# A change to a kernel

A Trainium2 kernel in Tile. Each change is traced through the code before it is run; then its result is given, and at the end why.

## The inputs

From the reference program:

~~~python
D_MODEL = 1024
BATCH = 1
SEQ = 256
DEPTH = 2
GRID_W = 64
CTX_LEN = 256
N_HEADS = 16
HEAD_DIM = D_MODEL // N_HEADS
NA_ROWS = 8
NA_COLS = 16
CONV_WIDTH = 3
FFN_HIDDEN = -(-8 * D_MODEL // (3 * 256)) * 256
EPS = 1e-6
NEG_INF = -1e30
N_MIXERS = 2
N_A = (DEPTH + 1) // 2
N_B = DEPTH // 2
A_HEADS = 4
A_DQK = D_MODEL // 8
A_DV = D_MODEL // 4
A_CHUNK = 64
A_TOK = 2 * A_HEADS * A_DQK + 2 * A_HEADS * A_DV + 2 * A_HEADS
B_HEADS = 16
B_KV_HEADS = 2
B_GROUP = B_HEADS // B_KV_HEADS
B_HD = D_MODEL // 16
B_WINDOW = 128
B_BLOCK = 128
B_TOK = (B_HEADS + 2 * B_KV_HEADS) * B_HD
ROT_DIM = B_HD // 4
ROPE_THETA = 500000.0
N_MEM = 256
M_HEADS = 4
M_HD = D_MODEL // 8
M_Q = M_HEADS * M_HD
A_IN = A_TOK + M_Q
B_IN = B_TOK + M_Q
A_OUT = A_HEADS * A_DV + M_Q
B_OUT = B_HEADS * B_HD + M_Q
D_FF = 256 * ((8 * D_MODEL // 3 + 255) // 256)
_drawn_inputs = setup_inputs
def setup_inputs(seed=0):
    out = dict(first_inputs(seed))
    for name, value in second_inputs(seed + 1).items():
        if name != "x":
            out[name + "_2"] = value
    return out
def setup_inputs(seed=0):
    import zlib
    import numpy as np
    out = dict(_drawn_inputs(seed))
    spreads = {}
    factors = {'attn_q_norm': 8.0,
     'attn_k_norm': 8.0,
     'attn_rpb': 8.0,
     'mem_norm_g_2': 8.0,
     'ffn1_norm_g_2': 4.127,
     'ffn2_norm_g_2': 4.383,
     'xa_q_norm_g_2': 8.0,
     'xa_k_norm_g_2': 8.0,
     'a_h_norm_g_2': 5.836,
     'b_q_norm_g_2': 24.637,
     'b_k_norm_g_2': 27.769,
     'b_sinks_2': 64.0}
    for name, (base, spread) in spreads.items():
        noise = np.random.default_rng([zlib.crc32(name.encode()), seed]).standard_normal(out[name].shape)
        drawn = base * np.exp(spread * noise) if base else spread * noise
        out[name] = __import__('jax').numpy.asarray(drawn.astype(out[name].dtype))
    for name, factor in factors.items():
        out[name] = (out[name] * factor).astype(out[name].dtype)
    return out
~~~

## The kernel

This version passes the check below. Parts that the changes do not touch are left out, as marked.

~~~python
from contextlib import ExitStack
from itertools import chain
import concourse.bass as bass
import concourse.tile as tile
from concourse import mybir
F32 = mybir.dt.float32
F32R = mybir.dt.float32r
I32 = mybir.dt.int32
AF = mybir.ActivationFunctionType
ALU = mybir.AluOpType
AX = mybir.AxisListType
PSUM = bass.MemoryType.PSUM
P = 128
D = 1024
KB = D // P
T = 256
HID = 2816
HB = HID // P
EPS = 1e-6
NEG = -1e30
RSQRT_SEED = float(0x5F3759DF)
TWO_PI = (6.28125, 0.0019350051879882812, 3.019916050561733e-07)
INV_2PI = 0.15915494309189535
W16 = None
def _two16():
    import math
    w = math.remainder(65536.0, 2.0 * math.pi)
    w1 = math.floor(w * 64.0) / 64.0
    w2 = math.floor((w - w1) * 16384.0) / 16384.0
    return w1, w2, w - w1 - w2
PCOLS = {}
# ... lines 32 to 45 left out
NPACK = _pack_layout()
CCOLS = {
# ... lines 48 to 50 left out
NCONST = 660
class WeightStream:
    UNIT = 1024
    def __init__(self, net, es, specs, raw_bufs, split_bufs, ahead):
        self.nc = net.nc
        self.specs = specs
        self.ahead = ahead
        self.raw_bufs = raw_bufs
        self.raw_pool = es.enter_context(net.tc.tile_pool(name="wraw", bufs=raw_bufs))
        self.split_pool = es.enter_context(net.tc.tile_pool(name="wsplit", bufs=split_bufs))
        self.loaded = 0
        self.split = 0
        self.used = 0
        self.raw = []
        self.ready = []
    def load(self, upto):
        while self.loaded < min(upto, len(self.specs)):
            ap, nk, ncol, _ = self.specs[self.loaded]
            raw = self.raw_pool.tile([P, self.UNIT], F32, name="wraw", tag="raw")
            self.nc.sync.dma_start(raw[:, : nk * ncol].rearrange("p (k c) -> p k c", k=nk), ap)
            self.raw.append((raw, nk, ncol))
            self.loaded += 1
    def _split(self):
# ... lines 74 to 79 left out
        else:
            hi = self.split_pool.tile([P, self.UNIT], F32R, name="whi", tag="hi")
            lo = self.split_pool.tile([P, self.UNIT], F32R, name="wlo", tag="lo")
# ... lines 83 to 86 left out
    def take(self):
        while self.split < len(self.specs) and self.split <= self.used + self.ahead:
            self._split()
        self.used += 1
        return self.ready.pop(0)
def wspec(w, k0, nk, c0, ncol, raw=False):
    return (w[k0 * P : (k0 + nk) * P, c0 : c0 + ncol].rearrange("(k p) c -> p k c", p=P), nk, ncol, raw)
def cols_units(w, c0, ncol, kblocks, raw=False):
    step = WeightStream.UNIT // ncol
    out = []
    i = 0
    while i < len(kblocks):
        n = 1
        while n < step and i + n < len(kblocks) and kblocks[i + n] == kblocks[i] + n:
            n += 1
        out.append(wspec(w, kblocks[i], n, c0, ncol, raw))
        i += n
    return out
MIX_PARTS = {"a": ([8, 9, 10, 11], [0, 1, 2, 3], [4, 5], [6, 7]), "b": ([8, 9, 10, 11], [0, 1, 2, 3], [4, 5], [6, 7])}
FFN0_PARTS = [(0, 12), (12, 22)]
def ada_units(w, j, raw):
    return cols_units(w, j * 512, 512, list(range(8)), raw)
def mix_units(w, parts):
    s = []
    for ks in parts:
        ncol = WeightStream.UNIT // len(ks)
        for c0 in range(0, D, ncol):
            s += cols_units(w, c0, ncol, ks)
    return s
def ffn_units(w_in, w_out, parts):
    s = []
    for b0, b1 in parts:
        for g in range(b0 // 2, b1 // 2):
            s += cols_units(w_in, g * 256, 256, list(range(8)))
            s += cols_units(w_in, HID + g * 256, 256, list(range(8)))
        for j in range(4):
            s += cols_units(w_out, j * 256, 256, list(range(b0, b1)))
    return s
class Net:
    def __init__(self, tc, a, out, es):
# ... lines 127 to 132 left out
        self.cp = es.enter_context(tc.tile_pool(name="const", bufs=1))
        self.tp = es.enter_context(tc.tile_pool(name="tmp", bufs=8))
        self.rp = es.enter_context(tc.tile_pool(name="rows", bufs=2))
        self.sp = es.enter_context(tc.tile_pool(name="small", bufs=2))
        self.psum = es.enter_context(ExitStack())
        self.banks(5, 3)
        self.pk = self.cp.tile([P, NPACK], F32, name="pk")
        self.kc = self.cp.tile([P, NCONST], F32, name="kc")
        nc.sync.dma_start(self.pk, a["pack"])
        nc.sync.dma_start(self.kc, a["consts"])
        self.ident = self.k("ident")
        self.ones = self.cp.tile([P, P], F32, name="ones")
        nc.vector.memset(self.ones, 1.0)
        self.mean = self.cp.tile([P, P], F32, name="mean")
        nc.vector.memset(self.mean, 1.0 / D)
        self.ones_r = self.cp.tile([P, P], F32R, name="ones_r")
        nc.scalar.copy(self.ones_r, self.ones)
        self.X = self.cp.tile([P, KB, T], F32, name="X")
        self.mod = self.cp.tile([P, 2, 48, 2], F32, name="mod")
        self.modA = self.cp.tile([P, 4, KB, 2], F32, name="modA")
    def banks(self, nmain, naux):
        self.psum.close()
        pool = self.tc.tile_pool
        self.pm = self.psum.enter_context(pool(name="pm", bufs=nmain, space=PSUM, reuse_waits="tile"))
        self.pa = self.psum.enter_context(pool(name="pa", bufs=naux, space=PSUM, reuse_waits="tile"))
    def p(self, name):
        lo, hi = PCOLS[name]
        return self.pk[:, lo:hi]
    def k(self, name):
        lo, hi = CCOLS[name]
        return self.kc[:, lo:hi]
    def tmp(self):
        return self.tp.tile([P, 512], F32, name="t", tag="t")
    def small(self, n, tag):
        return self.sp.tile([P, n], F32, name=tag, tag=tag)
    def main_bank(self):
        return self.pm.tile([P, 512], F32, name="pm", tag="pm")
    def aux_bank(self):
        return self.pa.tile([P, 512], F32, name="pa", tag="pa")
    def mm3(self, ps, ah, al, bh, bl, first, last):
        mm = self.nc.tensor.matmul
        mm(ps, ah, bh, start=first, stop=False)
        mm(ps, ah, bl, start=False, stop=False)
        mm(ps, al, bh, start=False, stop=last)
    def split(self, hi, lo, src, scale=None):
        nc = self.nc
        if scale is None:
            nc.scalar.copy(hi, src)
            nc.vector.tensor_tensor(lo, src, hi.bitcast(F32), ALU.subtract)
        else:
            nc.scalar.activation(hi, src, AF.Copy, scale=scale)
            nc.vector.scalar_tensor_tensor(lo, src, scale, hi.bitcast(F32), ALU.mult, ALU.subtract)
    def newton_exp(self, y, a):
        nc = self.nc
        n = a.shape[-1]
        g, t = self.tmp()[:, :n], self.tmp()[:, :n]
        nc.scalar.activation(t, a, AF.Ln)
        nc.scalar.activation(g, t, AF.Exp, scale=-0.5)
        nc.vector.scalar_tensor_tensor(t, g, -0.5, g, ALU.mult, ALU.mult)
        nc.vector.tensor_tensor(t, t, a, ALU.mult)
        nc.vector.scalar_tensor_tensor(y, t, 1.5, g, ALU.add, ALU.mult)
    def newton(self, y, a, tag):
        nc = self.nc
        n = a.shape[-1]
        if n > 64:
            g, t = self.tmp()[:, :n], self.tmp()[:, :n]
        else:
            g, t = self.small(n, tag + "_g"), self.small(n, tag + "_t")
        nc.vector.tensor_scalar(g.bitcast(I32), a.bitcast(I32), -0.5, RSQRT_SEED, ALU.mult, ALU.add)
        for i in range(3):
            nc.vector.scalar_tensor_tensor(t, g, -0.5, g, ALU.mult, ALU.mult)
            nc.vector.tensor_tensor(t, t, a, ALU.mult)
            nc.vector.scalar_tensor_tensor(y if i == 2 else g, t, 1.5, g, ALU.add, ALU.mult)
    def wstat(self, pss, xh, xl, kblocks):
        done = 0
        while done < len(kblocks):
            unit = self.ws.take()
            self.wstat_unit(unit, pss, xh, xl, kblocks, done)
            done += unit[2]
    def wstat_unit(self, unit, pss, xh, xl, kblocks, done):
        hi, lo, nk, ncol = unit
        for c in range(ncol // P):
            cs = slice(c * P, (c + 1) * P)
            for kk in range(nk):
                kb = kblocks[done + kk]
                self.mm3(pss[c], hi[:, kk, cs], lo[:, kk, cs], xh[:, kb, :], xl[:, kb, :],
                         done + kk == 0, done + kk == len(kblocks) - 1)
    def xstat_steps(self, bank, tiles, xh, xl, units):
        for i, t in enumerate(tiles):
            ts = slice(t * P, (t + 1) * P)
            ps = bank[:, i * T : (i + 1) * T]
            for kb in range(KB):
                hi, lo, _, _ = units[kb // 4]
                self.mm3(ps, xh[:, kb, ts], xl[:, kb, ts], hi[:, kb % 4, :], lo[:, kb % 4, :], kb == 0, kb == KB - 1)
            yield 2.6
    def take2(self):
        return [self.ws.take(), self.ws.take()]
    def xstat(self, bank, xh, xl):
        for _ in self.xstat_steps(bank, range(2), xh, xl, self.take2()):
            pass
    def partial(self, kblocks, yh, yl, evac):
        j = 0
        while j < KB // 2:
            unit = self.ws.take()
            nk, ncol = unit[2:]
            banks = [self.main_bank() for _ in range(ncol // T)]
            self.wstat_unit(unit, [b[:, c * T : (c + 1) * T] for b in banks for c in range(2)], yh, yl, kblocks, 0)
            for b in banks:
                evac(j, b)
                j += 1
            yield nk * ncol * 0.0025
    def squares(self, src, acc):
        nc = self.nc
        sq = self.tmp()
        n = src.shape[-1] if len(src.shape) == 2 else src.shape[1] * src.shape[2]
        v = sq[:, :n]
        nc.scalar.activation(v if len(src.shape) == 2 else v.rearrange("p (a t) -> p a t", a=src.shape[1]), src, AF.Square)
        new = self.rp.tile([P, 512], F32, name="acc", tag="acc")
        if acc is None:
            nc.vector.tensor_copy(new[:, :n], v)
        else:
            nc.vector.tensor_tensor(new[:, :n], acc[:, :n], v, ALU.add)
        return new
    def rstd_cols(self, accs, ntile, tag):
        nc = self.nc
        ps = self.aux_bank()
        for t in range(ntile):
            for i, acc in enumerate(accs):
                nc.tensor.matmul(ps[:, t : t + 1], acc[:, t * P : (t + 1) * P], self.mean[:, 0:1],
                                 start=i == 0, stop=i == len(accs) - 1)
        m = self.small(4, "rc_m")
        nc.vector.tensor_scalar(m[:, :ntile], ps[:, :ntile], EPS, None, ALU.add)
        r = self.small(4, tag)
        self.newton(r[:, :ntile], m[:, :ntile], "rc")
        return r
    def rows_from_cols(self, r, ntile):
        nc = self.nc
        dg = self.tmp()
        for t in range(ntile):
            nc.vector.tensor_scalar(dg[:, t * P : (t + 1) * P], self.ident, r[:, t : t + 1], None, ALU.mult)
        ps = self.aux_bank()
        nc.tensor.matmul(ps[:, : ntile * P], self.ones, dg[:, : ntile * P], start=True, stop=True)
        return ps
    def rstd_rows(self, acc):
        nc = self.nc
        ps = self.aux_bank()
        nc.tensor.matmul(ps[:, :T], self.mean, acc[:, :T], start=True, stop=False)
        nc.tensor.matmul(ps[:, :T], self.mean, acc[:, T:], start=False, stop=True)
        m = self.tmp()[:, :T]
        nc.vector.tensor_scalar(m, ps[:, :T], EPS, None, ALU.add)
        R = self.rp.tile([P, 2, T], F32, name="R", tag="R", bufs=1)
        self.newton(R[:, 0, :], m, "rr")
        nc.vector.tensor_copy(R[:, 1, :], R[:, 0, :])
        return R
    def gained(self, j, gain, xh, xl, acc):
        for kb in (2 * j, 2 * j + 1):
            self.split(xh[:, kb, :], xl[:, kb, :], self.X[:, kb, :], gain[:, kb : kb + 1])
        return self.squares(self.X[:, 2 * j : 2 * j + 2, :], acc)
    def ada_start(self):
        nc = self.nc
        sil = self.sil = self.cp.tile([P, 16], F32, name="sil")
        self.ada_pending = []
        nc.scalar.activation(sil, self.pk[:, 0:16], AF.Silu)
        self.c4 = self.cp.tile([P, KB, 4], F32R, name="c4")
        for v in range(2):
            s = sil[:, 8 * v : 8 * v + 8]
            self.split(self.c4[:, :, 2 * v], self.c4[:, :, 2 * v + 1], s)
    def ada_fast(self, layer, j):
        nc = self.nc
        ps = self.aux_bank()
        done = 0
        while done < KB:
            hi, lo, nk, _ = self.ws.take()
            for kk in range(nk):
                kb = done + kk
                nc.tensor.matmul(ps[0:4, :], self.c4[:, kb, :], hi[:, kk, :], start=kb == 0, stop=False)
                nc.tensor.matmul(ps[0:4, :], self.c4[:, kb, :], lo[:, kk, :], start=False, stop=kb == KB - 1)
            done += nk
        row = self.tmp()
        nc.scalar.copy(row[0:4, :], ps[0:4, :])
        yield
        pt = self.aux_bank()
        for b in range(4):
            nc.tensor.transpose(pt[:, 4 * b : 4 * b + 4], row[0:4, b * P : (b + 1) * P], self.ident[0:4, 0:4])
        m = self.mod[:, layer, 4 * j : 4 * j + 4, :]
        bias = self.p(f"b_ada{layer}")[:, 4 * j : 4 * j + 4, None].to_broadcast([P, 4, 2])
        col = self.small(16, "ada_col")
        nc.vector.tensor_copy(col, pt[:, :16])
        cv = col.rearrange("p (b v s) -> p b v s", b=4, v=2)
        nc.vector.tensor_tensor(m, cv[:, :, :, 0], cv[:, :, :, 1], ALU.add)
        nc.vector.tensor_tensor(m, m, bias, ALU.add)
    def ada_slow(self, layer, j, vecs):
        nc = self.nc
        accs = [self.adap.tile([P, 512], F32, name="ada_acc", tag=f"acc{v}") for v in range(vecs)]
        done = 0
        while done < KB:
            w, _, nk, _ = self.ws.take()
            for kk in range(nk):
                kb = done + kk
                for v in range(vecs):
                    c = self.sil[:, 8 * v + kb : 8 * v + kb + 1]
                    if kb == 0:
                        nc.vector.tensor_scalar(accs[v], w[:, kk, :], c, None, ALU.mult)
                    else:
                        nc.vector.scalar_tensor_tensor(accs[v], w[:, kk, :], c, accs[v], ALU.mult, ALU.add)
            done += nk
        yield
        pt = self.aux_bank()
        for b in range(4):
            for v in range(vecs):
                c = vecs * b + v
                nc.tensor.matmul(pt[:, c : c + 1], accs[v][:, b * P : (b + 1) * P], self.ones[:, 0:1], start=True, stop=True)
        bias = self.p(f"b_ada{layer}")[:, 4 * j : 4 * j + 4, None].to_broadcast([P, 4, vecs])
        nc.vector.tensor_tensor(self.mod[:, layer, 4 * j : 4 * j + 4, 0:vecs], pt[:, : 4 * vecs].rearrange("p (b v) -> p b v", b=4), bias, ALU.add)
    def ada_at(self, *at):
        self.ada_pending = [g for g in self.ada_pending if next(g, WAIT) is None]
        for layer, j in ADA_AT.get(at, []):
            g = self.ada_fast(layer, j) if (layer, j) in ADA_PE else self.ada_slow(layer, j, ada_vecs(layer, j))
            next(g)
            self.ada_pending.append(g)
    def ada_flush(self):
        for g in self.ada_pending:
            for _ in g:
                pass
        self.ada_pending = []
    def mod_scale(self, layer, which, half):
        nv = 2 - layer * which
        hs = slice(4 * half, 4 * half + 4)
        g = self.p(("norm_mix" if which == 0 else "norm_ffn") + str(layer))[:, hs, None].to_broadcast([P, 4, nv])
        sc = self.mod[:, layer, (3 * which + 1) * 8 + 4 * half : (3 * which + 1) * 8 + 4 * half + 4, 0:nv]
        self.nc.vector.scalar_tensor_tensor(self.modA[:, 2 * layer + which, hs, 0:nv], sc, 1.0, g, ALU.add, ALU.mult)
    def mvec(self, layer, piece, kb, v):
        return self.mod[:, layer, piece * 8 + kb, v : v + 1]
    def row_stats(self, accs, keep=None):
        r = self.rstd_cols(accs, 2, "rcol")
        R = self.rows_from_cols(r, 2)[:, :T]
        if keep is not None:
            self.nc.scalar.copy(keep, R)
            return keep
        return R
    def modulate(self, layer, which, v, src, R, blocks, xh, xl):
        nc = self.nc
        a = self.modA[:, 2 * layer + which, :, :]
        i = 0
        while i < len(blocks):
            n = 1 if i < 2 else 2
            kb = blocks[i]
            t = self.tmp()[:, : n * T].rearrange("p (k t) -> p k t", k=n)
            nc.vector.tensor_tensor(t, src[:, kb : kb + n, :], R[:, None, :].to_broadcast([P, n, T]), ALU.mult)
            for c in range(n):
                nc.scalar.activation(t[:, c, :], t[:, c, :], AF.Identity, bias=self.mvec(layer, 3 * which, kb + c, v),
                                     scale=a[:, kb + c, v : v + 1])
            self.split(xh[:, kb : kb + n, :], xl[:, kb : kb + n, :], t)
            i += n
    def gated_add(self, layer, piece, kb, v, dst, ps):
        self.nc.vector.scalar_tensor_tensor(dst[:, kb, :], ps, self.mvec(layer, piece, kb, v), dst[:, kb, :], ALU.mult, ALU.add)
    def block_squares(self, src, kb, accs):
        nc = self.nc
        sq = self.tmp()[:, :T]
        nc.scalar.activation(sq, src[:, kb, :], AF.Square)
        if not accs:
            return [sq]
        if kb == KB - 1:
            return accs + [sq]
        new = self.rp.tile([P, 512], F32, name="acc1", tag="acc")[:, :T]
        nc.vector.tensor_tensor(new, accs[0], sq, ALU.add)
        return [new]
    def ffn(self, xh, xl, sh, sl, n, parts, rows, evac, between=None):
        nc = self.nc
        R = None
        first = True
        k8 = list(range(8))
        for part, (b0, b1) in enumerate(parts):
            for g in range(b0 // 2, b1 // 2):
# ... lines 407 to 413 left out
                if n == 512 and first:
                    units = [self.ws.take() for _ in range(4)]
                    for v in range(2):
                        vs = slice(v * T, (v + 1) * T)
                        for i, dst in enumerate((gate, up)):
                            for h in range(2):
                                self.wstat_unit(units[2 * i + h], [d[:, vs] for d in dst], xh[:, :, vs], xl[:, :, vs], k8, 4 * h)
                else:
                    self.wstat(gate, xh, xl, k8)
                    self.wstat(up, xh, xl, k8)
                first = False
                if rows is not None and R is None:
                    R = rows()
# ... lines 427 to 442 left out
            kall = list(range(b1 - b0))
            if n == 512 and part == len(parts) - 1:
                for v in range(2):
                    vs = slice(v * T, (v + 1) * T)
# ... lines 447 to 459 left out
ADA_FIRST = (0, 2, 1, 3)
ADA_AT = {
# ... lines 462 to 468 left out
ADA_PE = set()
def ada_specs(w, *at):
    s = []
    for layer, j in ADA_AT.get(at, []):
        s += ada_units(w[layer], j, (layer, j) not in ADA_PE)
    return s
def ada_vecs(layer, j):
    return 2 if layer == 0 or j < 4 else 1
def stream_specs(a):
# ... lines 478 to 480 left out
    for j in ADA_FIRST:
        s += ada_units(w[0], j, False)
    for g in range(4):
        for c0 in (1024, 2048, 0):
            s += cols_units(a["conv_w_in"], c0 + g * 256, 256, k8)
        s += ada_specs(w, "conv", g)
    for v in range(2):
        for g in range(4):
            s += cols_units(a["conv_w_out"], g * 256, 256, k8)
            if v == 0:
                s += ada_specs(w, "conv_out", g)
    for part, (b0, b1) in enumerate(FFN0_PARTS):
        for g in range(b0 // 2, b1 // 2):
            s += cols_units(a["ffn_w_in"][0], g * 256, 256, k8)
# ... lines 495 to 514 left out
    for c0 in (3080, 3336):
        s += cols_units(wa, c0, 256, list(range(8)))
    s.append(wspec(wa, 0, 8, 3072, 8))
    for h in range(4):
        for c0 in ((0, 512) if h == 0 else (256, 768) if h == 2 else ()) + (1024, 2048):
# ... lines 520 to 529 left out
def conv_block(net):
# ... lines 531 to 535 left out
    Rk = net.rp.tile([P, 2, T], F32, name="R", tag="R", bufs=1)
    Rs = []
    for v, src in enumerate(both):
        accs = []
        for kb in range(KB):
            accs = net.block_squares(src, kb, accs)
        Rs.append(net.row_stats(accs, keep=Rk[:, v, :]))
    for i, j in enumerate(ADA_FIRST):
        for _ in net.ada_fast(0, j):
            pass
# ... lines 546 to 549 left out
    with tc.tile_pool(name="hid0", bufs=1) as hp, tc.tile_pool(name="ada", bufs=2) as net.adap:
        sh = hp.tile([P, 12, 512], F32R, name="sh")
        sl = hp.tile([P, 12, 512], F32R, name="sl")
        with tc.tile_pool(name="conv", bufs=1) as zp:
            zs = [zp.tile([P, 2, T + 2], F32, name=f"z{i}") for i in range(2)]
# ... lines 555 to 557 left out
            for g in range(4):
# ... lines 559 to 564 left out
                for c in range(2):
                    kb = 2 * g + c
                    z = zs[c]
                    cs = net.tmp()
                    nc.scalar.copy(cs, pc[c])
                    v = lambda t: t.rearrange("p (a t) -> p a t", a=2)
                    nc.vector.tensor_tensor(z[:, :, 1 : T + 1], v(pu[c]), v(cs), ALU.mult)
# ... lines 572 to 579 left out
            for v in range(2):
                accs = []
                for g in range(4):
                    ps = [net.main_bank()[:, :T] for _ in range(2)]
                    net.wstat(ps, sh[:, :, vsl[v]], sl[:, :, vsl[v]], k8)
                    for c in range(2):
                        net.gated_add(0, 2, 2 * g + c, v, both[v], ps[c])
                        accs = net.block_squares(both[v], 2 * g + c, accs)
                    if v == 0:
                        net.ada_at("conv_out", g)
                if v == 0:
                    net.ada_flush()
                    for half in range(2):
                        net.mod_scale(0, 1, half)
                net.modulate(0, 1, v, both[v], net.row_stats(accs), k8, xh[:, :, vsl[v]], xl[:, :, vsl[v]])
        state = {}
        def evac(part, j, c, ps, v):
            kb = 2 * j + c
            for i in range(2) if v is None else (v,):
                net.gated_add(0, 5, kb, i, both[i], ps[:, vsl[i]] if v is None else ps)
                if part == len(FFN0_PARTS) - 1:
                    state[i] = net.block_squares(both[i], kb, state.get(i, []))
                    if kb == KB - 1:
                        if i == 0:
                            for half in range(2):
                                net.mod_scale(1, 0, half)
                        net.modulate(1, 0, i, both[i], net.row_stats(state[i]), k8, xh[:, :, vsl[i]], xl[:, :, vsl[i]])
        net.ffn(xh, xl, sh, sl, 512, FFN0_PARTS, None, evac, net.ada_at)
WAIT = object()
def weave(main, side, ratio):
    done = [0.0, 0.0]
    seq = [main, side]
    live = [True, True]
    waits = [False, False]
    while any(live):
        i = int(live[1] and (not live[0] or done[1] < done[0] * ratio))
        if waits[i]:
            i = 1 - i
            assert live[i] and not waits[i]
        c = next(seq[i], None)
        if c is None:
            live[i] = False
        elif c is WAIT:
            waits[i] = True
            continue
        else:
            done[i] += c
        waits[1 - i] = False
def head_rstd(net, banks, heads, hd, tag, rc=None):
    nc = net.nc
    n = len(banks) * heads
    ss = net.small(n, tag + "_s")
    for i, b in enumerate(banks):
        sq = net.tmp()[:, : heads * hd]
        nc.scalar.activation(sq if len(b.shape) == 2 else sq.rearrange("p (t c) -> p t c", t=b.shape[1]), b, AF.Square)
# ... lines 635 to 639 left out
    else:
        t = rc.shape[1]
        rb = rc[:, :, None].to_broadcast([P, t, n // t])
        v = lambda ap: ap.rearrange("p (t h) -> p t h", t=t)
        nc.vector.scalar_tensor_tensor(v(ss), v(ss), 1.0 / hd, rb, ALU.mult, ALU.mult)
# ... lines 645 to 649 left out
def head_scale(net, dst, src, r, heads, hd):
    net.nc.vector.tensor_tensor(dst.rearrange("p (h d) -> p h d", h=heads), src.rearrange("p (h d) -> p h d", h=heads),
                                r[:, :, None].to_broadcast([P, heads, hd]), ALU.mult)
def attention_block(net):
    nc, tc, a = net.nc, net.tc, net.a
# ... lines 655 to 658 left out
    with ExitStack() as es:
        op = es.enter_context(tc.tile_pool(name="attn1", bufs=1))
        heads_pool = es.enter_context(ExitStack())
        ap = heads_pool.enter_context(tc.tile_pool(name="attn", bufs=2))
        oh = op.tile([P, 8, T], F32R, name="oh")
        ol = op.tile([P, 8, T], F32R, name="ol")
        NBIAS = 4
        bias_tile = op.tile([P, NBIAS + 1, T], F32, name="bias")
        nc.gpsimd.memset(bias_tile[:, NBIAS, :], 0.0)
        def load_bias(i):
            if i < 32:
                nc.sync.dma_start(bias_tile[:, i % NBIAS, :], a["bias"][i // 2, i % 2])
        for i in range(NBIAS - 1):
            load_bias(i)
        qz = [[op.tile([P, 4, T], F32R, name=f"qz{i}{h}") for h in range(2)] for i in range(2)]
        zero = net.tmp()
        nc.vector.memset(zero, 0.0)
        for i in range(2):
            for h in range(2):
                for b in range(2):
                    nc.scalar.copy(qz[i][h][:, 2 * b : 2 * b + 2, :].rearrange("p a t -> p (a t)"), zero)
        gq = op.tile([P, 1], F32, name="gq")
        nc.vector.tensor_scalar(gq, net.p("at_q"), 0.125, None, ALU.mult)
        gk = net.p("at_k")
        quarter = {}
        def project(q4):
            kh = ap.tile([P, 2, 512], F32R, name="kh", tag="kh")
            kl = ap.tile([P, 2, 512], F32R, name="kl", tag="kl")
# ... lines 687 to 694 left out
            yield from net.xstat_steps(kb[0], (0, 1), xh, xl, ku)
            pt = net.aux_bank()
            for t in range(2):
                for pr in range(2):
                    nc.tensor.transpose(pt[:, pr * T + t * P : pr * T + (t + 1) * P],
                                        qn[:, t * T + pr * P : t * T + (pr + 1) * P], net.ident)
            for e in range(2):
                rs = slice(64 * e, 64 * e + 64)
                net.split(qh[rs, e::2, :], ql[rs, e::2, :], pt[rs, :].rearrange("p (a t) -> p a t", a=2), gq[rs, :])
            vb = []
            if q4 == 0:
                vu = net.take2()
                vb.append(net.main_bank())
                yield from net.xstat_steps(vb[0], (0, 1), xh, xl, vu)
                kb.append(net.aux_bank())
            else:
                kb.append(net.main_bank())
            yield from net.xstat_steps(kb[1], (2, 3), xh, xl, ku)
            kr = head_rstd(net, kb, 8, 64, "kr")
            kn = []
            for i in range(2):
                kn.append(net.tmp())
                head_scale(net, kn[i], kb[i], kr[:, i, :], 8, 64)
            if q4 > 0:
                vu = net.take2()
                vb.append(net.main_bank())
                yield from net.xstat_steps(vb[0], (0, 1), xh, xl, vu)
            vb.append(net.main_bank())
            yield from net.xstat_steps(vb[1], (2, 3), xh, xl, vu)
            for pr in range(2):
                pt = net.aux_bank()
                for t in range(4):
                    nc.tensor.transpose(pt[:, t * P : (t + 1) * P],
                                        kn[t // 2][:, (t % 2) * T + pr * P : (t % 2) * T + (pr + 1) * P], net.ident)
                net.split(kh[:, pr, :], kl[:, pr, :], pt, gk)
            vh = ap.tile([P, 4, T], F32R, name="vh", tag="vh", bufs=1)
            vl = ap.tile([P, 4, T], F32R, name="vl", tag="vl", bufs=1)
# ... lines 732 to 735 left out
        def attend(q4):
# ... lines 737 to 755 left out
            def turn(i):
                hh, t = divmod(i, 2)
                if t == 0:
                    pts[hh] = (ap.tile([P, 4, T], F32R, name="pth", tag="pth"), ap.tile([P, 4, T], F32R, name="ptl", tag="ptl"))
                ex = exs.pop(i)
                pp = net.aux_bank()
                for b in range(4):
                    nc.tensor.transpose(pp[:, b * P : (b + 1) * P], ex[:, b * P : (b + 1) * P], net.ident)
                qs = slice(t * P, (t + 1) * P)
                net.split(pts[hh][0][:, :, qs], pts[hh][1][:, :, qs], pp.rearrange("p (b q) -> p b q", b=4))
            def values(hh):
                head = 4 * q4 + hh
                pr, e = divmod(hh, 2)
                pth, ptl = pts.pop(hh)
                o = net.aux_bank()[:, :T]
                vs = slice(pr * P, (pr + 1) * P)
                for b in range(4):
                    net.mm3(o, vh[:, b, vs], vl[:, b, vs], pth[:, b, :], ptl[:, b, :], b == 0, b == 3)
                rs = slice(64 * e, 64 * e + 64)
                net.split(oh[rs, head // 2, :], ol[rs, head // 2, :], o[rs, :])
# ... lines 776 to 791 left out
        halves = [net.xp.tile([P, KB * 512], F32R, name=n, tag=n).rearrange("p (u k t) -> p u k t", u=2, k=KB) for n in ("xh", "xl")]
# ... lines 793 to 795 left out
        sq = {"accs": []}
        def add(j, bank, squares=False):
            for c in range(2):
                net.gated_add(1, 2, 2 * j + c, 0, net.X, bank[:, c * T : (c + 1) * T])
                if squares:
                    sq["accs"] = net.block_squares(net.X, 2 * j + c, sq["accs"])
        def tail():
            yield from net.partial([0, 1, 2, 3], oh, ol, add)
            yield from memory_keys(net, mh, ml, r)
            yield from net.partial([4, 5], oh, ol, add)
# ... lines 806 to 810 left out
        accs = sq["accs"]
    mkp = net.es.enter_context(tc.tile_pool(name="memv", bufs=1, side="right", reuse_waits="tile"))
    net.mvh = mkp.tile([P, 2, 512], F32R, name="mvh")
    net.mvl = mkp.tile([P, 2, 512], F32R, name="mvl")
# ... lines 815 to 819 left out
    with tc.tile_pool(name="hid1", bufs=1, reuse_waits="tile") as hp:
        sh = hp.tile([P, HB, T], F32R, name="sh")
        sl = hp.tile([P, HB, T], F32R, name="sl")
        g1 = net.p("ffn1_g0")
        st = {"acc": None}
        def evac(part, j, c, ps, v):
            net.gated_add(1, 5, 2 * j + c, 0, net.X, ps)
            if c == 1:
                st["acc"] = net.gained(j, g1, xh2, xl2, st["acc"])
# ... lines 829 to 831 left out
RATIO_A = 0.4
RATIO_B = 1.0
def memory_in(net, mh, ml):
    nc, a = net.nc, net.a
    acc = None
    g = net.p("mem_g")
    for j in range(4):
        m = net.tmp().rearrange("p (k t) -> p k t", k=2)
        nc.sync.dma_start(m, a["memT"][j * 256 : (j + 1) * 256, :].rearrange("(k p) t -> p k t", p=P))
        for c in range(2):
            net.split(mh[:, 2 * j + c, :], ml[:, 2 * j + c, :], m[:, c, :], g[:, 2 * j + c : 2 * j + c + 1])
        acc = net.squares(m, acc)
    return net.rstd_cols([acc[:, :T], acc[:, T:]], 2, "mcol")
# ... lines 845 to 862 left out
def memory_values(net, mh, ml, r):
    for half in range(2):
        bank = net.main_bank()
        net.xstat(bank, mh, ml)
        for t in range(2):
            cs = slice(half * T, (half + 1) * T)
            net.split(net.mvh[:, t, cs], net.mvl[:, t, cs], bank[:, t * T : (t + 1) * T], r[:, t : t + 1])
def ffn2(net, xh, xl, acc, gain, last=False):
# ... lines 871 to 873 left out
    with tc.tile_pool(name="hid", bufs=1) as hp:
        sh = hp.tile([P, HB, T], F32R, name="sh")
        sl = hp.tile([P, HB, T], F32R, name="sl")
        def evac(part, j, c, ps, v):
            kb = 2 * j + c
            x = net.X[:, kb, :]
            nc.vector.scalar_tensor_tensor(x, ps, 0.5, x, ALU.mult, ALU.add)
            if last:
                nc.sync.dma_start(net.out[kb * P : (kb + 1) * P, :], x)
            elif c == 1:
                st["acc"] = net.gained(j, gain, nxh, nxl, st["acc"])
        net.ffn(xh, xl, sh, sl, T, [(0, HB)], lambda: net.rstd_rows(acc), evac)
    return nxh, nxl, st["acc"]
def memory_query(net, mp, layer, xh, xl, rc):
    nc = net.nc
    qh = mp.tile([P, 4, T], F32R, name="mqh")
    ql = mp.tile([P, 4, T], F32R, name="mql")
# ... lines 891 to 916 left out
    net.mq = (qh, ql, gc, rq)
    yield 0.5
def memory_heads(net, mp, yh, yl):
# ... lines 920 to 922 left out
    def keys(h):
        kk[h] = (mp.tile([P, T], F32R, name="mkh", tag="mkh", bufs=2), mp.tile([P, T], F32R, name="mkl", tag="mkl", bufs=2))
        net.split(kk[h][0], kk[h][1], net.mk[:, h, :], gc)
# ... lines 926 to 946 left out
    def turn(h):
        ex = exs.pop(h)
        pp = net.aux_bank()
        for t in range(2):
            for b in range(2):
                nc.tensor.transpose(pp[:, b * T + t * P : b * T + (t + 1) * P], ex[:, t * T + b * P : t * T + (b + 1) * P], net.ident)
        pts[h] = (mp.tile([P, 2, T], F32R, name="mpth", tag="mpth", bufs=2), mp.tile([P, 2, T], F32R, name="mptl", tag="mptl", bufs=2))
        net.split(pts[h][0], pts[h][1], pp.rearrange("p (b q) -> p b q", b=2))
    def values(h):
        pth, ptl = pts.pop(h)
        o = net.aux_bank()[:, :T]
        hs = slice(h * P, (h + 1) * P)
        for b in range(2):
            net.mm3(o, net.mvh[:, b, hs], net.mvl[:, b, hs], pth[:, b, :], ptl[:, b, :], b == 0, b == 1)
        net.split(yh[:, 8 + h, :], yl[:, 8 + h, :], o)
    keys(0)
    for step in range(6):
# ... lines 964 to 968 left out
        if step >= 2:
            values(step - 2)
            yield 0.65
def mixer_partials(net, parts, yh, yl, done):
    def add(j, bank):
        x = net.X[:, 2 * j : 2 * j + 2, :]
        net.nc.vector.tensor_tensor(x, bank.rearrange("p (c t) -> p c t", c=2), x, ALU.add)
    for ks in parts:
        while not done.issuperset(ks):
            yield WAIT
        yield from net.partial(ks, yh, yl, add)
def mixer_out(net, ks, yh, yl, gain):
    nxh, nxl = net.next_x()
    st = {"acc": None}
    def add(j, bank):
        x = net.X[:, 2 * j : 2 * j + 2, :]
        net.nc.vector.tensor_tensor(x, bank.rearrange("p (c t) -> p c t", c=2), x, ALU.add)
        st["acc"] = net.gained(j, gain, nxh, nxl, st["acc"])
    for _ in net.partial(ks, yh, yl, add):
        pass
    return nxh, nxl, st["acc"]
def mixer_a(net, xh, xl, acc, gain):
# ... lines 991 to 993 left out
    with tc.tile_pool(name="mixa", bufs=1) as mp:
        yh = mp.tile([P, 12, T], F32R, name="yh")
        yl = mp.tile([P, 12, T], F32R, name="yl")
# ... lines 997 to 999 left out
        qk = [mp.tile([P, 8, T], F32R, name=n) for n in ("qkh", "qkl")]
        sel = mp.tile([64, 4, P], F32R, name="sel")
# ... lines 1002 to 1004 left out
        rb = mp.tile([64, T], F32R, name="rb")
# ... lines 1006 to 1008 left out
        vts = [[mp.tile([P, 2, T + 2], F32R, name=f"v{n}{i}") for n in "hl"] for i in range(2)]
# ... lines 1010 to 1014 left out
        def gates(rc):
# ... lines 1016 to 1025 left out
            gc = mp.tile([P, 2, 8], F32, name="gc")
# ... lines 1027 to 1029 left out
            e1 = mp.tile([P, 2, 4], F32, name="e1")
            lf = mp.tile([P, 2, 4], F32, name="lf")
# ... lines 1032 to 1042 left out
            Fc = mp.tile([P, 2, 4], F32, name="Fc")
            Gc = mp.tile([P, 2, 4], F32, name="Gc")
# ... lines 1045 to 1050 left out
            G = net.tmp()[0:4, :T]
            nc.vector.tensor_copy(G, pr[0:4, :T])
            M = net.tmp()[0:4, :T]
# ... lines 1054 to 1060 left out
            em = mp.tile([P, 2, 4], F32, name="em")
# ... lines 1062 to 1064 left out
        with tc.tile_pool(name="mixm", bufs=1) as mm:
# ... lines 1066 to 1069 left out
            qs = mp.tile([P, 2], F32, name="qs")
            nc.vector.tensor_scalar(qs, rc[:, :2], P ** -0.5, None, ALU.mult)
            hrc = mp.tile([P, 2], F32, name="hrc")
            nc.vector.tensor_scalar(hrc, rc[:, :2], 0.5, None, ALU.mult)
            hg = net.p("h_g")
            def project():
                gg = gates(rc)
                yield next(gg)
                for h in range(4):
# ... lines 1079 to 1100 left out
                    og = mp.tile([P, 2, T], F32, name="og", tag="og", bufs=2)
# ... lines 1102 to 1110 left out
            def heads():
# ... lines 1112 to 1114 left out
                for h in range(4):
# ... lines 1116 to 1134 left out
                    sdh = mp.tile([P, 3 * P], F32R, name="sdh", tag="sdh", bufs=2)
                    sdl = mp.tile([P, 3 * P], F32R, name="sdl", tag="sdl", bufs=2)
# ... lines 1137 to 1175 left out
def rope_tables(net, mp):
    nc = net.nc
    pi = mp.tile([P, 2], I32, name="pi")
    nc.sync.dma_start(pi, net.a["pos"])
    pf = mp.tile([P, 2], F32, name="pf")
    nc.vector.tensor_copy(pf, pi)
    ang = mp.tile([P, 16], F32, name="ang")
# ... lines 1183 to 1187 left out
    def rounded(dst, src, scale):
        nc.vector.tensor_scalar(dst, src, scale, None, ALU.mult)
        nc.vector.tensor_scalar(dst, dst, magic, None, ALU.add)
        nc.vector.tensor_scalar(dst, dst, -magic, None, ALU.add)
    def reduce(x, n):
        rounded(n, x, INV_2PI)
        for c in TWO_PI:
            nc.vector.scalar_tensor_tensor(x, n, -c, x, ALU.mult, ALU.add)
    hi = mp.tile([P, 16], F32, name="hi16")
    rounded(hi, ang, 1.0 / 65536.0)
    parts = mp.tile([P, 48], F32, name="angp")
# ... lines 1199 to 1201 left out
    n48 = mp.tile([P, 48], F32, name="n48")
    reduce(parts, n48)
    cs = mp.tile([P, 32], F32, name="cs")
# ... lines 1205 to 1208 left out
    n32 = mp.tile([P, 32], F32, name="n32")
    reduce(cs, n32)
    nc.vector.tensor_scalar(cs, cs, 3.1415925, -3.1415925, ALU.min, ALU.max)
    tab = mp.tile([P, 32], F32, name="rope")
# ... lines 1213 to 1215 left out
def mixer_b(net, xh, xl, acc, gain):
    nc, tc = net.nc, net.tc
    net.banks(4, 4)
    with tc.tile_pool(name="mixb", bufs=1) as mp:
        yh = mp.tile([P, 12, T], F32R, name="yh")
        yl = mp.tile([P, 12, T], F32R, name="yl")
# ... lines 1222 to 1224 left out
        kh = mp.tile([P, 2, 2, T], F32R, name="kh")
        kl = mp.tile([P, 2, 2, T], F32R, name="kl")
        vh = mp.tile([P, 2, 2, 2, P], F32R, name="vh")
        vl = mp.tile([P, 2, 2, 2, P], F32R, name="vl")
        qt = [[mp.tile([P, 2, T], F32R, name=f"bq{i}{h}") for h in range(2)] for i in range(2)]
# ... lines 1230 to 1234 left out
        pth = [mp.tile([P, 2, 2, T], F32R, name=f"pth{i}") for i in range(2)]
        ptl = [mp.tile([P, 2, 2, T], F32R, name=f"ptl{i}") for i in range(2)]
# ... lines 1237 to 1240 left out
        for name in ("b_q", "b_k"):
            g = net.p(name)
            rot[name] = []
            for i, src in enumerate((net.cos, net.sin)):
                tab = mp.tile([P, 2, 16], F32, name=f"{name}_rot{i}")
# ... lines 1246 to 1248 left out
        gqc = mp.tile([P, 1], F32, name="gqc")
        nc.vector.tensor_scalar(gqc, net.p("b_qc"), 0.125, None, ALU.mult)
        gkc = net.p("b_kc")
        def normed(src, heads, name, tag):
# ... lines 1253 to 1258 left out
            w = [mp.tile([P, 2, heads, 16], F32, name="rp", tag=f"rp{i}{heads}", bufs=2) for i in range(2)]
# ... lines 1260 to 1264 left out
        with tc.tile_pool(name="mixm", bufs=1) as mm:
# ... lines 1266 to 1271 left out
            nsinks = mp.tile([P, 16], F32, name="nsinks")
# ... lines 1273 to 1348 left out
                def turn(i):
                    pair, t = divmod(i, 2)
                    nk = t + 1
                    ex = exs.pop(i)
                    ph, pl = pth[pair % 2], ptl[pair % 2]
                    qs = slice(t * P, (t + 1) * P)
                    pp = net.aux_bank()
                    for e in range(2):
                        for b in range(nk):
                            nc.tensor.transpose(pp[:, (b * 2 + e) * P : (b * 2 + e + 1) * P],
                                                ex[:, (e * nk + b) * P : (e * nk + b + 1) * P], net.ident)
                    net.split(ph[:, :nk, :, qs], pl[:, :nk, :, qs], pp[:, : nk * T].rearrange("p (b e q) -> p b e q", b=nk, e=2))
                def values(pair):
                    gk = pair // 4
                    ph, pl = pth[pair % 2], ptl[pair % 2]
                    o = net.aux_bank()[:, :T]
                    for b in range(2):
                        for e in range(2):
                            net.mm3(o, vh[:, b, gk, e, :], vl[:, b, gk, e, :], ph[:, b, e, :], pl[:, b, e, :], b + e == 0, b + e == 2)
                    net.split(yh[:, pair, :], yl[:, pair, :], o)
                    done.add(pair)
# ... lines 1370 to 1388 left out
def network(tc, a, out, es):
    net = Net(tc, a, out, es)
    nc = net.nc
    net.ws = WeightStream(net, es, stream_specs(a), 5, 4, 2)
    nc.sync.dma_start(net.X, a["xT"].rearrange("(k p) t -> p k t", p=P))
    net.mk = net.cp.tile([P, 4, T], F32, name="mk")
    net.eighth = net.cp.tile([P, 1], F32, name="eighth")
    nc.vector.memset(net.eighth, 0.125)
    net.x_pool = es.enter_context(ExitStack())
    net.xp = net.x_pool.enter_context(tc.tile_pool(name="xp", bufs=1))
    net.xh = net.xp.tile([P, KB * 512], F32R, name="xh", tag="xh").rearrange("p (k t) -> p k t", k=KB)
    net.xl = net.xp.tile([P, KB * 512], F32R, name="xl", tag="xl").rearrange("p (k t) -> p k t", k=KB)
    net.ctx_pool = es.enter_context(ExitStack())
    cpool = net.ctx_pool.enter_context(tc.tile_pool(name="ctx", bufs=1))
    net.C = cpool.tile([P, KB, T], F32, name="C")
# ... lines 1404 to 1406 left out
    def open_x():
        net.xp2 = es.enter_context(tc.tile_pool(name="xp2", bufs=1, side="right", reuse_waits="tile"))
        return net.next_x()
    def next_x():
        return (net.xp2.tile([P, KB, T], F32R, name="xh", tag="xh"), net.xp2.tile([P, KB, T], F32R, name="xl", tag="xl"))
    net.open_x = open_x
    net.next_x = next_x
    xh, xl, acc = attention_block(net)
    net.cos, net.sin = rope_tables(net, net.cp)
# ... lines 1416 to 1420 left out
    ffn2(net, xh, xl, acc, None, last=True)
# ... lines 1422 to 1429 left out
    def cols(v):
        return np.reshape(v, (-1, P)).T
    pack = np.zeros((P, NPACK), np.float32)
    def put(name, v):
        lo, hi = PCOLS[name]
        pack[: v.shape[0], lo:hi] = v
# ... lines 1436 to 1481 left out
    row, cl = tok // 64, tok % 64
    dr = row[None, :] - row[:, None] + 7
    rpb = f["attn_rpb"][0]
    bias = np.where(ok[cl[:, None], cl[None, :]][None], rpb[:, dr, dc[cl[:, None], cl[None, :]]], np.float32(NEG))
# ... lines 1486 to 1500 left out
def build(nc, arrays, net_fn=None):
    a = {n: nc.dram_tensor(f"in_{n}", v.shape, mybir.dt.from_np(v.dtype), kind="ExternalInput").ap() for n, v in arrays.items()}
    out = nc.dram_tensor("outT", (D, T), F32, kind="ExternalOutput").ap()
    with tile.TileContext(nc) as tc, ExitStack() as es:
        network(tc, a, out, es)
def kernel(**inputs):
    import numpy as np
    import concourse.bacc as bacc
    from concourse.bass_utils import run_bass_kernel_spmd
    arrays = host_arrays(inputs)
    nc = bacc.Bacc("TRN2", target_bir_lowering=False, num_devices=1)
    build(nc, arrays)
    r = run_bass_kernel_spmd(nc, [{f"in_{n}": v for n, v in arrays.items()}], core_ids=[0])
    return np.ascontiguousarray(r.results[0]["outT"].T).reshape(1, T, D)
~~~

## The check

Each version is built for the chip and then run in the instruction-level simulator with its race detector on. The run must end, and the outputs must be finite and agree with the reference within bounds. A version can fail by a data race, a semaphore race, a deadlock, NaN or inf, wrong values, a read of memory that it has not written, or a refusal by the build. The simulator fills memory that was never written with NaN and refuses most reads of bytes that still belong to an earlier tile. Tile gives a tile its slot at its first write; tiles of one tag take their slots in the order in which the code first writes them, while other ready work may be reordered; a deadlock over slots is found when the kernel is built. The race detector takes semaphore waits and drains, with what follows from them, as order. Queue order serves between TensorE's matmuls and transposes, except in the row-tile case below; on another engine it does not order a compute instruction's write after an earlier compute instruction's read, whatever the distance. It also counts as data races, when nothing orders them, two engines on one PSUM bank and 32-partition quadrant, reads included; two matmuls from different row tiles of one tiling mode into one bank and quadrant; and two Pool instructions in which different Q7 cores both read or both write the same 16 partitions, the cores being counted from each operand's start partition. A wait on an engine's compute instruction covers its earlier compute instructions. Most reads of SBUF or PSUM bytes last written under another tensor's name are refused, padding included.

## Change 1, to the kernel above

~~~diff
--- before.py
+++ after.py
@@ -291,6 +291,8 @@
     def ada_start(self):
         nc = self.nc
         sil = self.sil = self.cp.tile([P, 16], F32, name="sil")
+        self.pick = self.cp.tile([P, 4], F32R, name="pick")
+        nc.scalar.copy(self.pick, self.k("pick"))
         self.ada_pending = []
         nc.scalar.activation(sil, self.pk[:, 0:16], AF.Silu)
         self.c4 = self.cp.tile([P, KB, 4], F32R, name="c4")
@@ -336,14 +338,25 @@
                     else:
                         nc.vector.scalar_tensor_tensor(accs[v], w[:, kk, :], c, accs[v], ALU.mult, ALU.add)
             done += nk
+        parts = []
+        for v in range(vecs):
+            hi = self.adap.tile([P, 512], F32R, name="ada_hi", tag="hi")
+            lo = self.adap.tile([P, 512], F32R, name="ada_lo", tag="lo")
+            self.split(hi, lo, accs[v])
+            parts.append((hi, lo))
+        yield
+        ps = self.aux_bank()
+        for v, (hi, lo) in enumerate(parts):
+            nc.tensor.matmul(ps[0:2, :], self.pick[:, 2 * v : 2 * v + 2], hi, start=v == 0, stop=False)
+            nc.tensor.matmul(ps[0:2, :], self.pick[:, 2 * v : 2 * v + 2], lo, start=False, stop=v == vecs - 1)
+        row = self.tmp()
+        nc.scalar.copy(row[0:2, :], ps[0:2, :])
         yield
         pt = self.aux_bank()
         for b in range(4):
-            for v in range(vecs):
-                c = vecs * b + v
-                nc.tensor.matmul(pt[:, c : c + 1], accs[v][:, b * P : (b + 1) * P], self.ones[:, 0:1], start=True, stop=True)
-        bias = self.p(f"b_ada{layer}")[:, 4 * j : 4 * j + 4, None].to_broadcast([P, 4, vecs])
-        nc.vector.tensor_tensor(self.mod[:, layer, 4 * j : 4 * j + 4, 0:vecs], pt[:, : 4 * vecs].rearrange("p (b v) -> p b v", b=4), bias, ALU.add)
+            nc.tensor.transpose(pt[:, 2 * b : 2 * b + 2], row[0:2, b * P : (b + 1) * P], self.ident[0:2, 0:2])
+        bias = self.p(f"b_ada{layer}")[:, 4 * j : 4 * j + 4, None].to_broadcast([P, 4, 2])
+        nc.vector.tensor_tensor(self.mod[:, layer, 4 * j : 4 * j + 4, :], pt[:, :8].rearrange("p (b v) -> p b v", b=4), bias, ALU.add)
     def ada_at(self, *at):
         self.ada_pending = [g for g in self.ada_pending if next(g, WAIT) is None]
         for layer, j in ADA_AT.get(at, []):
@@ -601,6 +614,7 @@
                     state[i] = net.block_squares(both[i], kb, state.get(i, []))
                     if kb == KB - 1:
                         if i == 0:
+                            net.ada_flush()
                             for half in range(2):
                                 net.mod_scale(1, 0, half)
                         net.modulate(1, 0, i, both[i], net.row_stats(state[i]), k8, xh[:, :, vsl[i]], xl[:, :, vsl[i]])
~~~

### Trace

1. Hunks in the diff's order.
 - `ada_start`: new const tile `pick` [P, 4] F32R (16 bytes a partition), written by `nc.scalar.copy(self.pick, self.k("pick"))`.
 - `ada_slow`, first stage: tags `hi` and `lo` in pool `ada` (bufs=2), each [P, 512] F32R, filled by `split` from `accs[v]`.
 - `ada_slow`, new second stage: aux bank `ps[0:2, :]`, two matmuls a vector, and `row` from tag `t`.
 - `ada_slow`, third stage: four transposes into a second aux bank `pt`, then an add into both vector columns of `mod`.
 - `evac` in `conv_block`: `net.ada_flush()` before `mod_scale(1, 0, half)`.

2. The name `pick`. `k("pick")` looks up `CCOLS`, whose entries are in left-out lines, and the values come from `host_arrays`, also left out. The diff adds no entry, so the name has to be there already. `NCONST = 660` leaves room: `ident` takes 128, and if `sel` ([64, 4, P]) takes 512 and the rope frequencies 16, then 4 columns remain, which is the width read. That is consistent, not proof. The printed lines show no fault. `kc` arrives by DMA in `__init__`, and the copy is tracked after it.

3. Algebra. Before, column c = vecs*b+v was `accs[v]` block b times a ones column, a sum over 128 partitions. Now the stationary operand is [128, 2] and the moving one [128, 512], so the output is [2, 512], one whole 2 KiB bank. With `pick` rows 1,0,0,1, v=0 puts the sum in row 0 and zero in row 1, and v=1 adds zero to row 0 and the sum to row 1. A 4-wide constant sliced as `2 * v : 2 * v + 2` fits that reading. The transpose of `row[0:2, b*128:(b+1)*128]` gives [128, 2] at `pt[:, 2b:2b+2]`, so `pt[:, :8]` viewed as (b v) has block b and vector v in place.

4. Accumulation flags. For vecs=2 the order is hi0 start=True, lo0 False, hi1 start=(1==0)=False, lo1 stop=True. For vecs=1 it is hi0 start, lo0 stop. Only the first clears the bits, and every matmul covers the same 2 rows and 512 columns. Could a quadrant-wide bit leave stale data in a row that is read? The copy reads only rows 0:2, which the start matmul wrote. The Trainium skill's PSUM page describes the accumulate rule per bank and quadrant, and one open group in its own bank satisfies it.

5. vecs=1. `mod[..., 4j:4j+4, :]` now writes column 1 as well, from row 1. Row 1 is written by the first matmul (zero, through `pick` column 1), so it is not NaN and column 1 becomes the bias. Does something own that column? For layer 1, j >= 4, `mod_scale` with which=1 has nv = 2 - 1 = 1, and the printed `gated_add(1, ...)` calls pass v=0. Nothing shown needs another value there.

6. Legality. `hi` and `lo` are F32R outputs of ScalarE copy and VectorE subtract, the same `split` form as for weights. Stationary and moving are both F32R. The transposes are F32 data with an F32 2x2 identity, input and identity starting at partition 0. The last add has one PSUM input and one SBUF input; the second is a broadcast of `pk`. All legal.

7. Slots of `hi`/`lo`. A vecs=2 call takes both slots of each tag and holds them until the second stage. The next `ada_at` first advances pending generators, `next(g, WAIT)`, so their pick matmuls precede the next job's splits in code. With one job per point: trip 1 takes hi slots 0,1; trip 2 issues the matmuls reading 0,1, then writes new tiles once they are done. No cycle arises. Could one point list two vecs=2 jobs? The third `hi` would then wait on matmuls coded at the following point. Those matmuls depend on finished splits and an aux bank, not on the third `hi`, and ready work may pass a waiting copy. `ADA_AT` is left out, so the list lengths are unseen. No slot cycle is shown.

8. `row` across a yield. It holds one of 8 tag-`t` slots until the transposes at the next point. A doubled point holds two, leaving six for the running work. Its transposes need only `row`, `ident` and an aux bank. The aux pool has 3 banks; `ps` is freed by the copy before the yield, so nothing in PSUM is held across it. That closes the hold.

9. One point more of delay. A job begun at point n used to write `mod` at n+1 and now does so at n+2. Who reads too early?
 - Piece 2 of layer 0 (j=4,5) is read by `gated_add(0, 2, 2 * g + c, ...)` in the `conv_out` loop: g=0,1 need j=4 and g=2,3 need j=5. j=4 begun at ("conv", 0) or 1 is written by ("conv", 3) at the latest, and j=5 begun anywhere in `conv` is written by ("conv_out", 1), before g=2. j=4 at ("conv", 2) would be late, unless the hidden lines flush. The table is left out.
 - Pieces 3 and 4 of layer 0 are read after the existing `if v == 0: net.ada_flush()`, and that loop now drives both remaining stages, `for _ in g`.
 - Piece 5 of layer 0 is read first at the w_out of part 0, after six up-projection groups. If started by `conv_out`, the flush covers it too.
 - Layer 1 pieces 0 and 1 are read by `mod_scale(1, 0, half)` and `modulate(1, 0, ...)`. The added flush stands ahead of both, in the i == 0 branch at kb == 7, so v=1 comes after it as well.

10. Jobs still pending at the end of the block. The `ada` pool closes with the `with`; a job left half done would leave `mod` of layer 1 unwritten for attention. The added flush runs in the last part at v=0 and finishes everything begun by then. A later `ada_at` would have to sit between the v=0 and v=1 outputs; those `ffn` lines are left out, and the printed two-pass loop gives no reason for one.

11. Weight stream. `ws.take()` is called only before the first yield, so the order against `ada_specs` is unchanged by the later stages and by the flush.

12. Space. Growth is 2 tags x 2 slots x 2048 = 8192 bytes during `conv_block`. The visible residents:
 - `xh`/`xl` 32768, `X` 8192, `C` 8192, `sh`/`sl` 49152.
 - raw 20480, split weights 32768, tmp 16384, rows 6144.
 - z 4128, old acc tags 8192, `mk` 4096.
 - ones/mean/ones_r 1536, `kc` 2640, mod, modA, c4 and sil about 1216.

 The total is 195888, or 204080 with the growth and 204096 with `pick`. The Trainium skill's SBUF page gives about 208 KiB = 212992 usable. About 8.9 KB is left for `pk`, `eighth`, the tiles that `rope_tables` takes from the const pool, the small tags and hidden conv tiles; `pk` is plausibly 1 to 2 KB. The total cannot be closed in bytes, but the visible part fits.

13. Races. `accs`, `hi`, `lo`, `row`, `ps`, `pt` and `mod` are all Tile tiles, so cross-engine accesses get waits. The ScalarE read of `ps` follows the last matmul on that tile, and `pt` is a distinct bank while `ps` lives. Precision rises no further than a hi/lo pair, with weights that are exactly 0 or 1.

14. Weighing. No fault is met in the printed lines. The riskiest new accesses are the `mod` reads now served one point later, closed for layer 1 by `net.ada_flush()` ahead of `mod_scale(1, 0, half)` and for layer 0's modulation by the existing flush. The remaining exposure is in the unseen `ADA_AT` and `CCOLS`. The forecast is a pass.

Verdict before the run: it passes the check (chance of passing: 77 in 100).

### Result

The version passed the check.

## Why change 1 passed

A near version read memory that it had not written, or went out of bounds:

~~~text
RuntimeError: Attempt to read data for sbuf tensor mod_84 (id: 12) accessed memory that's uninitialized
~~~

From that version to this one:

~~~diff
--- before.py
+++ after.py
@@ -615,4 +615,5 @@
                     if kb == KB - 1:
                         if i == 0:
+                            net.ada_flush()
                             for half in range(2):
                                 net.mod_scale(1, 0, half)
~~~

In the kernel before the change an `ada_slow` job has one bare `yield`, so the next `ada_at` resumes it and writes `mod`. The change adds a second `yield`, so the write comes one `ada_at` later. Layer 1's shift and scale are consumed inside `evac`: `mod_scale(1, 0, half)` reads piece 1, and `modulate(1, 0, ...)` reads piece 0 through `mvec`.

The added `net.ada_flush()` runs `for _ in g` over every pending job. The remaining stages, with the add into `self.mod`, therefore stand in the code before both reads.

The near version differs only by lacking that line. Its run ended with `mod_84` read as "uninitialized". The message names no instruction; the reader is the `gated_add(1, 5, ...)` in `attention_block`, the first read of the piece left unwritten. The deciding rule comes from the code and the message: Tile can order a read only after a write already traced, and here the write was still inside a suspended generator.

Before the change, the shorter pipeline finished the late job without a flush. Which job was late depends on `ADA_AT`, whose entries are left out. The layer 0 modulation reads have their own flush after the `conv_out` loop.

On a chip. No chip run of this version is shown, and a pass in the simulator leaves that open.

The trace in hindsight. The forecast was right. Steps 9 and 10 decided it: step 9 counted the extra point of delay, and step 10 named the added flush as what finishes the jobs still pending at the end of the block, the one line whose absence made the near version fail. Recounted, step 12's 195888, 204080 and 204096 bytes hold, leaving about 8,700 of about 212,800.

Steps 2 and 3 guessed the entry and values of `pick`; steps 7, 9 and 10 rested on the unseen `ADA_AT` and `ffn` lines, and step 12 on unseen tiles. The pass settles that the name exists, the values serve, the slots do not deadlock, the space fits and no layer 0 read comes too early in the simulator.

To carry over. When a generator that fills a shared tile gains a `yield`, recount at which call its last stage now writes, and check that a flush or resume stands in the code before every first read of that tile.
